# A change to a kernel

A Trainium2 kernel in Tile for eight cores. Each change is traced through the code before it is run; then its result is given, and at the end why.

## The reference

~~~python
import math
import jax, jax.numpy as jnp
from jax import lax
import numpy as np
D_MODEL = 2048
BATCH = 1
SEQ = 512
DEPTH = 1
CHUNK = 64
LEFT_CHUNKS = 8
BAND = LEFT_CHUNKS + 1
MIX_WIDTH = D_MODEL
ATTN_WIDTH = MIX_WIDTH // 2
POOL_WIDTH = MIX_WIDTH - ATTN_WIDTH
HEAD_DIM = 128
N_HEADS = ATTN_WIDTH // HEAD_DIM
REL_CLIP = 128
POOL_WINDOWS = (2, 4, 8, 16)
N_POOL_GROUPS = len(POOL_WINDOWS)
POOL_GROUP = POOL_WIDTH // N_POOL_GROUPS
IN_WIDTH = 3 * ATTN_WIDTH + POOL_WIDTH
D_FF = 5632
CONV_WIDTH = 3
NORM_EPS = 1e-6
kernel_name = "hybrid_chunked_attn_multiscale_pool_convffn"
def rms_norm(x, g):
    xf = x.astype(jnp.float32)
    y = xf * lax.rsqrt(jnp.mean(xf * xf, axis=-1, keepdims=True) + NORM_EPS)
    return (y * g.astype(jnp.float32)).astype(x.dtype)
def _band_bias_index():
    q_pos = np.arange(CHUNK) + LEFT_CHUNKS * CHUNK
    k_pos = np.arange(BAND * CHUNK)
    rel = np.clip(q_pos[:, None] - k_pos[None, :], -REL_CLIP, REL_CLIP)
    return (rel + REL_CLIP).astype(np.int32)
def chunked_attention(q, k, v, rel_bias):
    B, S, H, Dh = q.shape
    N = S // CHUNK
    qc = q.reshape(B, N, CHUNK, H, Dh)
    pad = ((0, 0), (LEFT_CHUNKS * CHUNK, 0), (0, 0), (0, 0))
    kc = jnp.pad(k, pad).reshape(B, N + LEFT_CHUNKS, CHUNK, H, Dh)
    vc = jnp.pad(v, pad).reshape(B, N + LEFT_CHUNKS, CHUNK, H, Dh)
    scale = 1.0 / math.sqrt(Dh)
    scores = jnp.concatenate(
        [jnp.einsum('bnqhd,bnkhd->bnhqk', qc, kc[:, j:j + N],
                    preferred_element_type=jnp.float32) for j in range(BAND)],
        axis=-1) * scale
    bias = rel_bias.astype(jnp.float32)[:, _band_bias_index()]
    scores = scores + bias[None, None]
    key_chunk = np.repeat(np.arange(BAND), CHUNK)
    valid = (jnp.arange(N)[:, None] + key_chunk[None, :]) >= LEFT_CHUNKS
    scores = jnp.where(valid[None, :, None, None, :], scores, jnp.float32(-1e30))
    probs = jax.nn.softmax(scores, axis=-1).astype(v.dtype)
    out = 0.0
    for j in range(BAND):
        out = out + jnp.einsum('bnhqk,bnkhd->bnqhd',
                               probs[..., j * CHUNK:(j + 1) * CHUNK], vc[:, j:j + N])
    return out.reshape(B, S, H, Dh)
def multiscale_pool(u, pool_w, pool_scale):
    B, S, _ = u.shape
    uf = u.astype(jnp.float32)
    cs = jnp.cumsum(uf, axis=1)
    pos_count = jnp.arange(1, S + 1, dtype=jnp.float32)
    groups = []
    for g, w in enumerate(POOL_WINDOWS):
        sl = slice(g * POOL_GROUP, (g + 1) * POOL_GROUP)
        csg = cs[..., sl]
        shifted = jnp.pad(csg, ((0, 0), (w, 0), (0, 0)))[:, :S]
        count = jnp.minimum(pos_count, jnp.float32(w))[None, :, None]
        groups.append((csg - shifted) / count - uf[..., sl])
    pooled = jnp.stack(groups, axis=2).astype(u.dtype)
    mixed = jnp.einsum('bsgc,gcd->bsgd', pooled, pool_w).reshape(B, S, POOL_WIDTH)
    return mixed * pool_scale
def causal_dwconv(u, conv_w, conv_b):
    S = u.shape[1]
    up = jnp.pad(u, ((0, 0), (CONV_WIDTH - 1, 0), (0, 0)))
    out = conv_b
    for t in range(CONV_WIDTH):
        out = out + up[:, t:t + S] * conv_w[t]
    return out
def setup_float32(seed: int = 0) -> dict:
    key = jax.random.key(0)
    ks = jax.random.split(key, 16)
    f32 = jnp.float32
    nrm = lambda k, shape, s: jax.random.normal(k, shape, f32) * s
    gain = lambda k, n: 1.0 + 0.02 * jax.random.normal(k, (DEPTH, n), f32)
    return {
        "x": nrm(ks[0], (BATCH, SEQ, D_MODEL), 1.0),
        "pre_mix_g": gain(ks[1], D_MODEL),
        "w_in": nrm(ks[2], (DEPTH, D_MODEL, IN_WIDTH), D_MODEL ** -0.5),
        "rel_bias": nrm(ks[3], (DEPTH, N_HEADS, 2 * REL_CLIP + 1), 0.1),
        "pool_w": nrm(ks[4], (DEPTH, N_POOL_GROUPS, POOL_GROUP, POOL_GROUP), POOL_GROUP ** -0.5),
        "pool_scale": gain(ks[5], POOL_WIDTH),
        "w_o": nrm(ks[6], (DEPTH, MIX_WIDTH, D_MODEL), MIX_WIDTH ** -0.5),
        "post_mix_g": gain(ks[7], D_MODEL),
        "pre_ffn_g": gain(ks[8], D_MODEL),
        "w_up": nrm(ks[9], (DEPTH, D_MODEL, 2 * D_FF), D_MODEL ** -0.5),
        "conv_w": nrm(ks[10], (DEPTH, CONV_WIDTH, 2 * D_FF), CONV_WIDTH ** -0.5),
        "conv_b": nrm(ks[11], (DEPTH, 2 * D_FF), 0.01),
        "w_down": nrm(ks[12], (DEPTH, D_FF, D_MODEL), D_FF ** -0.5),
        "post_ffn_g": gain(ks[13], D_MODEL),
    }
def reference_float32(x, pre_mix_g, w_in, rel_bias, pool_w, pool_scale, w_o, post_mix_g,
              pre_ffn_g, w_up, conv_w, conv_b, w_down, post_ffn_g):
    B, S, _ = x.shape
    for l in range(DEPTH):
        h = rms_norm(x, pre_mix_g[l])
        z = h @ w_in[l]
        q = z[..., :ATTN_WIDTH].reshape(B, S, N_HEADS, HEAD_DIM)
        k = z[..., ATTN_WIDTH:2 * ATTN_WIDTH].reshape(B, S, N_HEADS, HEAD_DIM)
        v = z[..., 2 * ATTN_WIDTH:3 * ATTN_WIDTH].reshape(B, S, N_HEADS, HEAD_DIM)
        u = z[..., 3 * ATTN_WIDTH:]
        a = chunked_attention(q, k, v, rel_bias[l]).reshape(B, S, ATTN_WIDTH)
        p = multiscale_pool(u, pool_w[l], pool_scale[l])
        m = jnp.concatenate([a, p], axis=-1) @ w_o[l]
        x = x + rms_norm(m, post_mix_g[l])
        h = rms_norm(x, pre_ffn_g[l])
        up = causal_dwconv(h @ w_up[l], conv_w[l], conv_b[l])
        y = (jax.nn.gelu(up[..., :D_FF], approximate=True) * up[..., D_FF:]) @ w_down[l]
        x = x + rms_norm(y, post_ffn_g[l])
    return x
_drawn_inputs = setup_float32
def setup_float32(seed=0):
    import zlib
    import numpy as np
    out = dict(_drawn_inputs(seed))
    spreads = {}
    factors = {'pre_mix_g': 3.249,
     'rel_bias': 5.425,
     'pool_scale': 3.342,
     'post_mix_g': 3.428,
     'pre_ffn_g': 3.434,
     'conv_b': 6.831,
     'post_ffn_g': 4.813}
    for name, (base, spread) in spreads.items():
        noise = np.random.default_rng([zlib.crc32(name.encode()), seed]).standard_normal(out[name].shape)
        drawn = base * np.exp(spread * noise) if base else spread * noise
        out[name] = __import__('jax').numpy.asarray(drawn.astype(out[name].dtype))
    for name, factor in factors.items():
        out[name] = (out[name] * factor).astype(out[name].dtype)
    return out
def setup_inputs():
    return {k: jnp.asarray(v).astype(jnp.bfloat16) for k, v in setup_float32(0).items()}
def reference(**inputs):
    out = reference_float32(**{k: v.astype(jnp.float32) for k, v in inputs.items()})
    return jax.tree.map(lambda v: v.astype(jnp.bfloat16), out)
~~~

## The kernel

This version passes the check below.

~~~python
import concourse.bass as bass
from concourse import mybir
from concourse.masks import make_identity
AF = mybir.ActivationFunctionType
OP = mybir.AluOpType
BF = mybir.dt.bfloat16
F32 = mybir.dt.float32
I32 = mybir.dt.int32
AX = mybir.AxisListType.X
GROUPS = [list(range(8))]
NT = 4
T = 128
D = 2048
FF = 5632
FC = 704
EPS = 1e-6
def input_shard_spec():
    c8 = ("core_a", "core_b", "hbm")
    return {
        "rel_bias": (None, c8, None),
        "w_o": (None, None, c8),
        "w_down": (None, None, c8),
        "post_mix_g": (None, c8),
        "pre_ffn_g": (None, c8),
        "post_ffn_g": (None, c8),
    }
def kernel(tc, ins, outs):
    nc = tc.nc
    out = outs[0]
    x = ins["x"]
    from contextlib import ExitStack
    with ExitStack() as es:
        cst = es.enter_context(tc.sbuf_pool(name="cst", bufs=1))
        wk = es.enter_context(tc.sbuf_pool(name="wk", bufs=2))
        dram = es.enter_context(tc.tile_pool(name="dram", bufs=1, space=bass.MemoryType.DRAM))
        pp = es.enter_context(tc.psum_pool(name="pp", bufs=1))
        def ps(tag, bufs, dt=F32, n=512):
            return pp.tile([128, n], dt, name=tag, tag=tag, bufs=bufs)
        from concourse.mybir import EngineType as ET
        es.enter_context(tc.manual_schedule(engines={ET.PE, ET.Activation, ET.DVE, ET.Pool, ET.SP}))
        xs = [cst.tile([128, D], BF, name=f"x{t}", tag=f"x{t}") for t in range(NT)]
        win = cst.tile([128, 16, 4, 128], BF, name="win", tag="win")
        xo = [cst.tile([128, 256], BF, name=f"xo{t}") for t in range(NT)]
        wo = cst.tile([128, 16, 256], BF, name="wo")
        wop = cst.tile([128, 8, 256], BF, name="wop")
        pwx = cst.tile([128, 2, 8, 256], BF, name="pwx", tag="actall1")
        wupa = cst.tile([128, 16, 2, 256], BF, name="wupa")
        wupb = cst.tile([128, 16, 2, 448], BF, name="wupb")
        wuph = cst.tile([128, 16, 2, 64], BF, name="wuph")
        wdn = cst.tile([128, 44, 256], BF, name="wdn")
        ga_r = cst.tile([16, 128], BF, name="ga_r")
        gb_r = cst.tile([10, 128], BF, name="gb_r")
        cr = cst.tile([8, FC], BF, name="cr")
        g1b = cst.tile([128, 256], BF, name="g1b")
        g3b = cst.tile([128, 256], BF, name="g3b")
        bx = cst.tile([1, 512], BF, name="bx")
        hk = cst.tile([128, 256], BF, name="hk")
        bxd = dram.tile([1, 512], BF, name="bxd")
        dss = [cst.tile([128, 1], F32, name=f"dss{t}") for t in range(NT)]
        zs = [cst.tile([128, 512], BF, name=f"z{t}") for t in range(NT)]
        qTs = [cst.tile([128, T], BF, name=f"qT{t}") for t in range(NT)]
        kT = cst.tile([128, NT * T], BF, name="kT")
        xTs = [cst.tile([128, 16, T], BF, name=f"xT{t}", tag=f"xT{t}") for t in range(NT)]
        apT = [cst.tile([128, 2, T], BF, name=f"apT{t}") for t in range(NT)]
        apall = [cst.tile([128, 8, 2, T], BF, name=f"apall{t}", tag=f"x{t}") for t in range(NT)]
        st = [cst.tile([128, 3], F32, name=f"st{t}") for t in range(NT)]
        stall = [cst.tile([128, 9, 3], F32, name=f"stall{t}") for t in range(NT)]
        mgs = [cst.tile([128, 256], F32, name=f"mg{t}") for t in range(NT)]
        h2s = [cst.tile([128, 2, T + 2], BF, name=f"h2s{t}") for t in range(NT)]
        h2all = [cst.tile([128, 8, 2, T + 2], BF, name=f"h2all{t}", tag=f"xT{t}" if t < 3 else "h2all3") for t in range(NT)]
        x2 = [cst.tile([128, 256], F32, name=f"x2_{t}") for t in range(NT)]
        acts = [cst.tile([128, 5, T], BF, name=f"acts{t}") for t in range(NT)]
        acth = [cst.tile([64, T], BF, name=f"acth{t}") for t in range(NT)]
        actall = [cst.tile([128, 8, 5, T], BF, name=f"actall{t}", tag=("win", "actall1")[t % 2]) for t in range(NT)]
        acthall = [cst.tile([128, 8, T], BF, name=f"acthall{t}", tag=f"acthall{t % 2}") for t in range(NT)]
        s2 = [cst.tile([128, 1], F32, name=f"s2_{t}") for t in range(NT)]
        s2all = [cst.tile([128, 9, 1], F32, name=f"s2all{t}") for t in range(NT)]
        osl = [cst.tile([128, 256], BF, name=f"osl{t}") for t in range(NT)]
        oall = [cst.tile([128, 8, 256], BF, name=f"oall{t}", tag=f"x{t}") for t in range(NT)]
        ident = cst.tile([128, 128], BF, name="ident")
        anti = cst.tile([128, 128], BF, name="anti")
        ones = cst.tile([1, 128], BF, name="ones")
        m1 = cst.tile([1, 128], BF, name="m1")
        m2 = cst.tile([1, 128], BF, name="m2")
        mhalf = cst.tile([128, 1], F32, name="mhalf")
        band = cst.tile([128, 3, 128], BF, name="band")
        gaT = cst.tile([128, 16], F32, name="gaT")
        gbT = cst.tile([128, 10], F32, name="gbT")
        prT = cst.tile([128, 40], F32, name="prT")
        prH = cst.tile([128, 4], F32, name="prH")
        rstds = [cst.tile([128, 1], F32, name=f"rstd{t}") for t in range(NT)]
        warm = cst.tile([1, 8], F32, name="warm")
        def load_x(t):
            nc.sync.dma_start(out=xs[t][:], in_=x[0, t * T:(t + 1) * T, :])
        nc.sync.dma_start(out=ga_r[:], in_=ins["pre_mix_g"][0, :].rearrange("(k p) -> k p", p=128))
        load_x(0)
        load_x(1)
        load_x(2)
        pid = nc.sync.partition_id()
        wsrc = ins["w_in"][0, :, :].rearrange("(k p) (s c) -> p k s c", p=128, s=4)
        for k0, k1 in ((0, 4), (4, 8), (8, 12), (12, 14), (14, 16)):
            for s in range(4):
                nc.sync.dma_start(out=win[:, k0:k1, s, :],
                                  in_=wsrc[:, k0:k1, s, bass.ds(pid * 128, 128)])
        load_x(3)
        nc.sync.dma_start(out=gb_r[0:2, :], in_=ins["pre_ffn_g"][0, :].rearrange("(k p) -> k p", p=128))
        nc.sync.dma_start(out=gb_r[2:10, :], in_=ins["pool_scale"][0, :].rearrange("(k p) -> k p", p=128))
        nc.sync.dma_start(out=cr[0:6, :], in_=ins["conv_w"][0].rearrange("t (v c) -> (t v) c", v=2)[:, bass.ds(pid * FC, FC)])
        nc.sync.dma_start(out=cr[6:8, :], in_=ins["conv_b"][0].rearrange("(v c) -> v c", v=2)[:, bass.ds(pid * FC, FC)])
        late = []
        def load(out, in_):
            d = nc.sync.dma_start(out=out, in_=in_)
            if len(late) >= 3:
                tc.add_manual_dep(d.ins, late[-3].ins.name,
                                  mybir.DependencyInfo(mybir.DependencyClass.Sync, mybir.DependencyReason.DATA),
                                  reason="keep the DMA queue short")
            late.append(d)
        pwsrc = ins["pool_w"][0].rearrange("g (h p) d -> p (g h) d", p=128)
        for b in range(2):
            load(pwx[:, 0, b * 4:b * 4 + 4, :], pwsrc[:, b * 4:b * 4 + 4, :])
        wosrc = ins["w_o"][0].rearrange("(k p) c -> p k c", p=128)
        for k0 in range(8, 16, 4):
            load(wo[:, k0:k0 + 4, :], wosrc[:, k0:k0 + 4, :])
        for k0 in range(0, 8, 4):
            load(wo[:, k0:k0 + 4, :], wosrc[:, k0:k0 + 4, :])
        load(g1b[:], ins["post_mix_g"][0:1, :].broadcast_to([128, 256]))
        for t in range(NT):
            load(xo[t][:], x[0, t * T:(t + 1) * T, bass.ds(pid * 256, 256)])
        usrc = ins["w_up"][0].rearrange("(k p) (v c) -> p k v c", p=128, v=2)
        for k0 in range(0, 16, 4):
            for v in range(2):
                load(wupa[:, k0:k0 + 4, v, :], usrc[:, k0:k0 + 4, v, bass.ds(pid * FC, 256)])
        for k0 in range(0, 16, 2):
            for v in range(2):
                load(wupb[:, k0:k0 + 2, v, :], usrc[:, k0:k0 + 2, v, bass.ds(pid * FC + 256, 448)])
        load(g3b[:], ins["post_ffn_g"][0:1, :].broadcast_to([128, 256]))
        wds = ins["w_down"][0]
        wdr = wds.rearrange("(r f) c -> r f c", r=8)
        for r in range(8):
            load(wdn[:, r * 5:(r + 1) * 5, :], wdr[r, 0:640, :].rearrange("(j p) c -> p j c", p=128))
        for h in range(2):
            load(wdn[h * 64:(h + 1) * 64, 40:44, :],
                 wds.rearrange("(q h f) c -> h f q c", q=4, h=2)[h, 640:704, :, :])
        nc.gpsimd.dma_start(out=bx[0:1, 0:257], in_=ins["rel_bias"][0, :, :])
        make_identity(nc, ident[:])
        nc.vector.memset(warm[:], 0.0)
        nc.scalar.activation(out=warm[:, 0:1], in_=warm[:, 1:2], func=AF.Exp)
        nc.gpsimd.memset(anti[:], 0.0)
        nc.gpsimd.affine_select(out=anti[:], in_=anti[:], compare_op=OP.not_equal, fill=1.0, base=-127,
                                pattern=[[1, 128]], channel_multiplier=1)
        lag_i = wk.tile([128, 2, 128], I32, name="lag_i", bufs=1)
        pos_i = wk.tile([128, 128], I32, name="pos_i", bufs=1)
        nc.gpsimd.iota(lag_i[:], pattern=[[128, 2], [1, 128]], base=0, channel_multiplier=-1)
        nc.gpsimd.iota(pos_i[:], pattern=[[1, 128]], base=1, channel_multiplier=0)
        nc.gpsimd.tensor_copy(out=bx[0:1, 257:512], in_=bx[0:1, 256:257].broadcast_to([1, 255]))
        nc.gpsimd.dma_start(out=bxd[:], in_=bx[:])
        bxa = bxd[:]
        nc.gpsimd.dma_start(out=hk[:], in_=bass.AP(bxa.tensor, bxa.offset + 1, [[1, 128], [1, 256]]))
        nc.vector.memset(mhalf[:], -0.5)
        nc.vector.memset(ones[:], 1.0)
        nc.vector.memset(m1[:], 0.0)
        nc.vector.memset(m1[:, 0:64], 1.0)
        nc.vector.memset(m2[:], 0.0)
        nc.vector.memset(m2[:, 64:128], -1e30)
        nc.vector.memset(h2s[0][:, :, 0:2], 0.0)
        wtab = wk.tile([128, 4], F32, name="wtab", bufs=1)
        for g, w in enumerate((2, 4, 8, 16)):
            nc.vector.memset(wtab[:, g:g + 1], float(w))
        for t in range(NT):
            nc.vector.memset(stall[t][:, 8, :], 0.0)
            nc.vector.memset(stall[t][:, 8, 0:1], EPS)
            nc.vector.memset(s2all[t][:, 8, :], EPS)
        pid_v = nc.vector.partition_id()
        def bands():
            wv = wk.tile([128, 1], F32, name="wv", bufs=1)
            wr = wk.tile([128, 1], F32, name="wr", bufs=1)
            lag = mgs[0][:].rearrange("p (b f) -> p b f", b=2)
            msk = mgs[1][:].rearrange("p (b f) -> p b f", b=2)
            pos = mgs[2][:, 0:128]
            nc.vector.tensor_copy(out=wv[:], in_=wtab[:, bass.ds(pid_v // 2, 1)])
            nc.vector.reciprocal(out=wr[:], in_=wv[:])
            nc.vector.tensor_copy(out=lag, in_=lag_i[:])
            nc.vector.tensor_copy(out=pos, in_=pos_i[:])
            nc.vector.tensor_scalar(out=msk, in0=lag, scalar1=wv[:], scalar2=None, op0=OP.is_lt)
            nc.vector.scalar_tensor_tensor(out=msk, in0=lag, scalar=0.0, in1=msk, op0=OP.is_ge, op1=OP.mult)
            nc.vector.tensor_scalar(out=pos, in0=pos, scalar1=wv[:], scalar2=None, op0=OP.min)
            nc.vector.reciprocal(out=pos, in_=pos)
            nc.vector.tensor_tensor(out=pos, in0=pos, in1=msk[:, 0, :], op=OP.mult)
            nc.vector.tensor_tensor(out=band[:, 0, :], in0=pos, in1=ident[:], op=OP.subtract)
            nc.vector.scalar_tensor_tensor(out=band[:, 1, :], in0=msk[:, 0, :], scalar=wr[:], in1=ident[:],
                                           op0=OP.mult, op1=OP.subtract)
            nc.vector.tensor_scalar(out=band[:, 2, :], in0=msk[:, 1, :], scalar1=wr[:], scalar2=None, op0=OP.mult)
        def rsqrt(y, v):
            nc.gpsimd.tensor_tensor(out=y, in0=v, in1=mhalf[:], op=OP.pow)
        class Sends:
            def __init__(self, stream, outs_):
                self.es = ExitStack()
                self.cc = self.es.enter_context(tc.collective(replica_groups=GROUPS, sems=len(outs_), stream=stream,
                                                              shared_outs=[d for o in outs_ for d in o]))
                self.free = list(self.cc.sems)
            def send(self, *pairs):
                sem = self.free.pop(0)
                tot = 0
                for d, s, p in pairs:
                    tot += self.cc.remote_dma_broadcast_einops(d, s, remote_sem=sem, repeat=p)
                self.cc.wait_inc(sem, tot, acquire=[d for d, _, _ in pairs])
            def close(self):
                assert not self.free
                self.es.close()
        def sumsq(t):
            nc.scalar.activation(out=wuph[:].rearrange("p k v c -> p (k v c)"), in_=xs[t][:], func=AF.Square, scale=float(D) ** -0.5, accum_out=dss[t][:])
        def rstd_a(t):
            nc.vector.tensor_scalar(out=dss[t][:], in0=dss[t][:], scalar1=EPS, scalar2=None, op0=OP.add)
            rsqrt(rstds[t][:], dss[t][:])
        def xpose(t, hh):
            tp = ps("tr", 2, BF, 1024)
            for k in range(8):
                nc.tensor.transpose(tp[:, k * 128:(k + 1) * 128],
                                    xs[t][:, (hh * 8 + k) * 128:(hh * 8 + k + 1) * 128], ident[:])
            nc.vector.tensor_tensor(out=xTs[t][:, hh * 8:(hh + 1) * 8, :],
                                    in0=tp[:].rearrange("p (k f) -> p k f", k=8),
                                    in1=gaT[:, hh * 8:(hh + 1) * 8].unsqueeze(2).broadcast_to([128, 8, 128]),
                                    op=OP.mult)
        def zmm(t, zp, ks):
            for k in ks:
                nc.tensor.matmul(zp[:], lhsT=xTs[t][:, k, :], rhs=win[:, k, :, :].rearrange("p s c -> p (s c)"),
                                 start=(k == 0), stop=(k == 15))
        def zevac(t, zp):
            nc.scalar.activation(out=zs[t][:], in_=zp[:], func=AF.Copy, scale=rstds[t][:])
        def qk(t):
            tq = ps("tr", 2, BF, 1024)
            nc.tensor.transpose(tq[:, 0:128], zs[t][:, 0:128], ident[:])
            nc.tensor.transpose(tq[:, 128:256], zs[t][:, 128:256], ident[:])
            nc.vector.tensor_scalar(out=qTs[t][:], in0=tq[:, 0:128], scalar1=128.0 ** -0.5, scalar2=None, op0=OP.mult)
            nc.vector.tensor_copy(out=kT[:, t * T:(t + 1) * T], in_=tq[:, 128:256])
        def scores(t):
            n = (t + 1) * T
            sp = ps("big", 3)
            nc.tensor.matmul(sp[:, 0:n], lhsT=qTs[t][:], rhs=kT[:, 0:n], start=True, stop=False)
            if t >= 1:
                nc.tensor.matmul(sp[:, (t - 1) * T:t * T], lhsT=hk[:, 128:256], rhs=anti[:], start=False, stop=False)
            if t >= 2:
                nc.tensor.matmul(sp[:, 0:(t - 1) * T], lhsT=ones[:], rhs=bx[0:1, 256:256 + (t - 1) * T],
                                 start=False, stop=False)
            nc.tensor.matmul(sp[:, t * T:n], lhsT=m1[:], rhs=m2[:], start=False, stop=False)
            nc.tensor.matmul(sp[:, t * T:n], lhsT=hk[:, 0:128], rhs=anti[:], start=False, stop=True)
            return sp
        def softmax(t, sp):
            n = (t + 1) * T
            nmx = wk.tile([128, 1], F32, name="nmx")
            nc.vector.reduce_max(out=nmx[:], in_=sp[:, 0:n], axis=AX, negate=True)
            pr = wk.tile([128, 512], BF, name="pr", bufs=3)
            ssum = wk.tile([128, 1], F32, name="ssum", bufs=3)
            nc.scalar.activation(out=pr[:, 0:n], in_=sp[:, 0:n], func=AF.Exp, bias=nmx[:], accum_out=ssum[:])
            return pr, ssum
        def normp(t, pr, ssum):
            n = (t + 1) * T
            nc.vector.reciprocal(out=ssum[:], in_=ssum[:])
            nc.vector.tensor_scalar(out=pr[:, 0:n], in0=pr[:, 0:n], scalar1=ssum[:], scalar2=None, op0=OP.mult)
        def pv(t, pr):
            n = (t + 1) * T
            tp = ps("tr", 2, BF, 1024)
            for j in range(t + 1):
                nc.tensor.transpose(tp[:, j * T:(j + 1) * T], pr[:, j * T:(j + 1) * T], ident[:])
            pT = wk.tile([128, 512], BF, name="pT")
            nc.vector.tensor_copy(out=pT[:, 0:n], in_=tp[:, 0:n])
            return pT
        def pv2(t, pT):
            op = ps("acc", 3)
            for j in range(t + 1):
                nc.tensor.matmul(op[:, 0:128], lhsT=zs[j][:, 256:384], rhs=pT[:, j * T:(j + 1) * T],
                                 start=(j == 0), stop=(j == t))
            nc.scalar.copy(out=apT[t][:, 0, :], in_=op[:, 0:128])
        def pooled(t):
            op = ps("acc", 3)
            nc.tensor.matmul(op[:, 0:T], lhsT=zs[t][:, 384:512], rhs=band[:, 0 if t == 0 else 1, :], start=True,
                             stop=(t == 0))
            if t:
                nc.tensor.matmul(op[:, 0:T], lhsT=zs[t - 1][:, 384:512], rhs=band[:, 2, :], start=False, stop=True)
            nc.scalar.copy(out=apT[t][:, 1, :], in_=op[:, 0:T])
        def pool_t(i):
            tp = ps("tr", 2, BF, 1024)
            for q in range(4):
                b = i * 4 + q
                for h in range(2):
                    nc.tensor.transpose(tp[:, q * 256 + h * 128:q * 256 + (h + 1) * 128],
                                        pwx[:, 0, (b // 2) * 2 + h, (b % 2) * 128:(b % 2 + 1) * 128], ident[:])
            for q in range(4):
                b = i * 4 + q
                nc.scalar.activation(out=pwx[:, 1, b, :], in_=tp[:, q * 256:(q + 1) * 256], func=AF.Copy,
                                     scale=gbT[:, 2 + b:3 + b])
        def pool_o(g):
            op = ps("big", 3)
            for h in range(2):
                for dh in range(2):
                    nc.tensor.matmul(op[:, h * 256:(h + 1) * 256], lhsT=pwx[:, 1, g * 2 + dh, h * 128:(h + 1) * 128],
                                     rhs=wo[:, 8 + g * 2 + dh, :], start=(dh == 0), stop=(dh == 1))
            nc.vector.tensor_copy(out=wop[:, g * 2:g * 2 + 2, :], in_=op[:].rearrange("p (h c) -> p h c", h=2))
        def params():
            tp = ps("tr", 2, BF, 1024)
            for j in range(5):
                nc.tensor.transpose(tp[:, j * 8:(j + 1) * 8], cr[:, j * 128:(j + 1) * 128], ident[0:8, 0:8])
            nc.tensor.transpose(tp[0:64, 40:48], cr[:, 640:704], ident[0:8, 0:8])
            nc.tensor.transpose(tp[:, 48:58], gb_r[:], ident[0:10, 0:10])
            nc.vector.tensor_copy(out=gbT[:], in_=tp[:, 48:58])
            nc.vector.tensor_copy(out=prT[:], in_=tp[:, 0:40])
            hv = tp[0:64, 40:48].rearrange("p (i v) -> p i v", v=2)
            for v in range(2):
                nc.vector.tensor_copy(out=prH[v * 64:(v + 1) * 64, :], in_=hv[:, :, v])
        def mix(t):
            mp = ps("acc", 3)
            for r in range(8):
                nc.tensor.matmul(mp[:, 0:256], lhsT=apall[t][:, r, 0, :], rhs=wo[:, r, :], start=(r == 0), stop=False)
                nc.tensor.matmul(mp[:, 0:256], lhsT=apall[t][:, r, 1, :], rhs=wop[:, r, :], start=False, stop=(r == 7))
            junk = wk.tile([128, 256], BF, name="junka")
            junkb = wk.tile([128, 256], BF, name="junkb")
            nc.vector.tensor_tensor(out=mgs[t][:], in0=mp[:, 0:256], in1=g1b[:], op=OP.mult)
            nc.scalar.activation(out=junk[:], in_=mp[:, 0:256], func=AF.Square, scale=float(D) ** -0.5,
                                 accum_out=st[t][:, 0:1])
            nc.vector.scalar_tensor_tensor(out=junkb[:], in0=mgs[t][:], scalar=2.0 / D, in1=xo[t][:], op0=OP.mult,
                                           op1=OP.mult, accum_out=st[t][:, 1:2])
            junkc = wk.tile([128, 256], BF, name="junka")
            nc.scalar.activation(out=junkc[:], in_=mgs[t][:], func=AF.Square, scale=float(D) ** -0.5,
                                 accum_out=st[t][:, 2:3])
        def h2calc(t):
            sm = wk.tile([128, 3], F32, name="sm")
            nc.vector.tensor_reduce(out=sm[:], in_=stall[t][:].rearrange("p r s -> p s r"), axis=AX, op=OP.add)
            r1 = wk.tile([128, 1], F32, name="r1")
            rsqrt(r1[:], sm[:, 0:1])
            q = wk.tile([128, 1], F32, name="q")
            nc.gpsimd.tensor_scalar(out=q[:], in0=sm[:, 2:3], scalar1=r1[:], scalar2=sm[:, 1:2], op0=OP.mult, op1=OP.add)
            v2 = wk.tile([128, 1], F32, name="vc")
            nc.gpsimd.tensor_scalar(out=v2[:], in0=q[:], scalar1=r1[:], scalar2=dss[t][:], op0=OP.mult, op1=OP.add)
            r2 = wk.tile([128, 1], F32, name="r2")
            rsqrt(r2[:], v2[:])
            nc.vector.scalar_tensor_tensor(out=x2[t][:], in0=mgs[t][:], scalar=r1[:], in1=xo[t][:], op0=OP.mult,
                                           op1=OP.add)
            h2 = wk.tile([128, 256], BF, name="h2")
            nc.vector.tensor_scalar(out=h2[:], in0=x2[t][:], scalar1=r2[:], scalar2=None, op0=OP.mult)
            return h2
        def h2send(t, h2):
            tp = ps("tr", 2, BF, 1024)
            for j in range(2):
                nc.tensor.transpose(tp[:, j * 128:(j + 1) * 128], h2[:, j * 128:(j + 1) * 128], ident[:])
            nc.scalar.activation(out=h2s[t][:, 0, 2:T + 2], in_=tp[:, 0:128], func=AF.Copy, scale=gbT[:, 0:1])
            nc.vector.tensor_scalar(out=h2s[t][:, 1, 2:T + 2], in0=tp[:, 128:256], scalar1=gbT[:, 1:2], scalar2=None,
                                    op0=OP.mult)
            if t:
                nc.vector.tensor_copy(out=h2s[t][:, :, 0:2], in_=h2s[t - 1][:, :, T:T + 2])
            B.send((h2all[t][:], h2s[t][:], "R p j f -> S p R j f"))
        def conv(up, col, dst):
            nc.scalar.activation(out=dst, in_=up[:, 2:T + 2], func=AF.Identity, scale=col(2), bias=col(3))
            nc.vector.scalar_tensor_tensor(out=dst, in0=up[:, 1:T + 1], scalar=col(1), in1=dst, op0=OP.mult, op1=OP.add)
            nc.vector.scalar_tensor_tensor(out=dst, in0=up[:, 0:T], scalar=col(0), in1=dst, op0=OP.mult, op1=OP.add)
        def up_lhsT(k, v, j):
            if j < 2:
                return wupa[:, k, v, j * 128:(j + 1) * 128]
            return wupb[:, k, v, (j - 2) * 128:(j - 1) * 128]
        def up_mm(t, lhs):
            hv = h2all[t][:].rearrange("p r j f -> p (r j) f")
            u = ps("acc", 3)
            for k in range(16):
                nc.tensor.matmul(u[:, 0:T + 2], lhsT=lhs(k), rhs=hv[:, k, :], start=(k == 0), stop=(k == 15))
            return u
        def up_pair(t, j):
            cs = []
            for v in range(2):
                u = up_mm(t, lambda k: up_lhsT(k, v, j))
                c = wk.tile([128, T], F32, name=f"cv{v}", bufs=2)
                conv(u, lambda i: prT[:, j * 8 + i * 2 + v:j * 8 + i * 2 + v + 1], c[:])
                cs.append(c)
            g = wk.tile([128, T], F32, name="gel", bufs=2)
            nc.scalar.activation(out=g[:], in_=cs[0][:], func=AF.Gelu_apprx_tanh)
            nc.vector.tensor_tensor(out=acts[t][:, j, :], in0=g[:], in1=cs[1][:], op=OP.mult)
        def up_half(t):
            u = up_mm(t, lambda k: wuph[:, k, :, :].rearrange("p v c -> p (v c)"))
            c = wk.tile([128, T], F32, name="cvh", bufs=2)
            conv(u, lambda i: prH[:, i:i + 1], c[:])
            g = wk.tile([64, T], F32, name="gelh", bufs=2)
            nc.scalar.activation(out=g[:], in_=c[0:64, :], func=AF.Gelu_apprx_tanh)
            vv = wk.tile([64, T], F32, name="vvh", bufs=2)
            nc.scalar.copy(out=vv[:], in_=c[64:128, :])
            nc.vector.tensor_tensor(out=acth[t][:], in0=g[:], in1=vv[:], op=OP.mult)
        def act_outs(t):
            return [actall[t][:], acthall[t][0:64, :, :]]
        def o_outs(t):
            return [[s2all[t][:, 0:8, :]], [oall[t][:]]]
        def send_act(B, t):
            B.send((actall[t][:], acts[t][:], "R p j f -> S p R j f"),
                   (acthall[t][0:64, :, :], acth[t][:], "R p f -> S p R f"))
        def merge_half(t):
            nc.vector.tensor_copy(out=acthall[t][64:128, 0::2, :], in_=acthall[t][0:64, 1::2, :])
        ygs = {}
        def down(B, t):
            yp = ps("acc", 3)
            for r in range(8):
                for j in range(5):
                    nc.tensor.matmul(yp[:, 0:256], lhsT=actall[t][:, r, j, :], rhs=wdn[:, r * 5 + j, :],
                                     start=(r == 0 and j == 0), stop=False)
            for q in range(4):
                nc.tensor.matmul(yp[:, 0:256], lhsT=acthall[t][:, 2 * q, :], rhs=wdn[:, 40 + q, :], start=False,
                                 stop=(q == 3))
            junk = wk.tile([128, 256], BF, name="junka")
            nc.scalar.activation(out=junk[:], in_=yp[:, 0:256], func=AF.Square, scale=float(D) ** -0.5,
                                 accum_out=s2[t][:])
            yg = wk.tile([128, 256], F32, name="yg")
            nc.vector.tensor_tensor(out=yg[:], in0=yp[:, 0:256], in1=g3b[:], op=OP.mult)
            ygs[t] = yg
            B.send((s2all[t][:, 0:8, :], s2[t][:], "R p s -> S p R s"))
        def finish(B, t):
            sm = wk.tile([128, 1], F32, name="sm2")
            nc.vector.tensor_reduce(out=sm[:], in_=s2all[t][:].rearrange("p r s -> p s r"), axis=AX, op=OP.add)
            r3 = wk.tile([128, 1], F32, name="r3")
            rsqrt(r3[:], sm[:])
            nc.vector.scalar_tensor_tensor(out=osl[t][:], in0=ygs[t][:], scalar=r3[:], in1=x2[t][:], op0=OP.mult,
                                           op1=OP.add)
            B.send((oall[t][:], osl[t][:], "R p f -> S p R f"))
            nc.sync.dma_start(out=out[0, t * T:(t + 1) * T, :], in_=oall[t][:].rearrange("p r f -> p (r f)"))
        tp = ps("tr", 2, BF, 1024)
        nc.tensor.transpose(tp[:, 0:16], ga_r[:], ident[0:16, 0:16])
        nc.vector.tensor_copy(out=gaT[:], in_=tp[:, 0:16])
        for t in range(3):
            sumsq(t)
            xpose(t, 0)
            xpose(t, 1)
        for t in range(3):
            rstd_a(t)
        bands()
        zps = [ps("big", 3) for _ in range(3)]
        for k0, k1 in ((0, 4), (4, 8), (8, 12), (12, 14)):
            for t in range(3):
                zmm(t, zps[t], range(k0, k1))
        zmm(0, zps[0], range(14, 16))
        zevac(0, zps[0])
        zmm(1, zps[1], range(14, 16))
        zevac(1, zps[1])
        zmm(2, zps[2], range(14, 16))
        qk(0)
        zevac(2, zps[2])
        sp0 = scores(0)
        qk(1)
        s0 = softmax(0, sp0)
        pooled(0)
        sp1 = scores(1)
        qk(2)
        normp(0, *s0)
        s1 = softmax(1, sp1)
        pT0 = pv(0, s0[0])
        sp2 = scores(2)
        pv2(0, pT0)
        B = Sends("a", [[apall[t][:]] for t in range(NT)] + [[stall[t][:, 0:8, :]] for t in range(NT)]
                  + [[h2all[t][:]] for t in range(NT)])
        def send_ap(t):
            B.send((apall[t][:], apT[t][:], "R p j f -> S p R j f"))
        def send_st(t):
            B.send((stall[t][:, 0:8, :], st[t][:], "R p s -> S p R s"))
        send_ap(0)
        params()
        pooled(1)
        normp(1, *s1)
        s2_ = softmax(2, sp2)
        pT1 = pv(1, s1[0])
        pool_t(0)
        pooled(2)
        pv2(1, pT1)
        send_ap(1)
        normp(2, *s2_)
        pool_t(1)
        pT2 = pv(2, s2_[0])
        pool_o(0)
        pool_o(1)
        pv2(2, pT2)
        send_ap(2)
        sumsq(3)
        xpose(3, 0)
        pool_o(2)
        xpose(3, 1)
        pool_o(3)
        rstd_a(3)
        mix(0)
        send_st(0)
        zp3 = ps("big", 3)
        zmm(3, zp3, range(0, 8))
        mix(1)
        send_st(1)
        zmm(3, zp3, range(8, 16))
        zevac(3, zp3)
        mix(2)
        send_st(2)
        qk(3)
        h20 = h2calc(0)
        sp3 = scores(3)
        s3 = softmax(3, sp3)
        pooled(3)
        normp(3, *s3)
        h21 = h2calc(1)
        h2send(0, h20)
        pT3 = pv(3, s3[0])
        pv2(3, pT3)
        nc.scalar.activation(out=warm[:, 0:1], in_=warm[:, 1:2], func=AF.Gelu_apprx_tanh)
        send_ap(3)
        h22 = h2calc(2)
        h2send(1, h21)
        up_pair(0, 0)
        h2send(2, h22)
        up_pair(0, 1)
        mix(3)
        send_st(3)
        up_pair(1, 0)
        up_pair(1, 1)
        h23 = h2calc(3)
        up_pair(2, 0)
        h2send(3, h23)
        B.close()
        up_pair(2, 1)
        up_pair(3, 0)
        up_pair(3, 1)
        nc.vector.tensor_copy(out=wuph[:], in_=wupb[:, :, :, 384:448])
        for j in range(2, 5):
            up_pair(0, j)
        up_half(0)
        B3 = Sends("c", [act_outs(0), act_outs(1)] + o_outs(0))
        send_act(B3, 0)
        for j in range(2, 5):
            up_pair(1, j)
        merge_half(0)
        up_half(1)
        send_act(B3, 1)
        down(B3, 0)
        for j in range(2, 5):
            up_pair(2, j)
            if j == 3:
                finish(B3, 0)
                B3.close()
        merge_half(1)
        up_half(2)
        B4 = Sends("d", [act_outs(2)] + o_outs(1))
        send_act(B4, 2)
        down(B4, 1)
        for j in range(2, 5):
            up_pair(3, j)
            if j == 3:
                finish(B4, 1)
                B4.close()
        merge_half(2)
        up_half(3)
        B5 = Sends("e", [act_outs(3)] + o_outs(2) + o_outs(3))
        send_act(B5, 3)
        down(B5, 2)
        merge_half(3)
        finish(B5, 2)
        down(B5, 3)
        finish(B5, 3)
        B5.close()
~~~

## The check

Each version is built for the chip and then run in the instruction-level simulator with its race detector on. The run must end, and the outputs must be finite and agree with the reference within bounds. A version can fail by a data race, a semaphore race, a deadlock, NaN or inf, wrong values, a read of memory that it has not written, or a refusal by the build. The simulator fills memory that was never written with NaN and refuses most reads of bytes that still belong to an earlier tile. Tile gives a tile its slot at its first write; tiles of one tag take their slots in the order in which the code first writes them, while other ready work may be reordered; a deadlock over slots is found when the kernel is built.

## Change 1, to the kernel above

~~~diff
--- before.py
+++ after.py
@@ -40,13 +40,13 @@
         es.enter_context(tc.manual_schedule(engines={ET.PE, ET.Activation, ET.DVE, ET.Pool, ET.SP}))
         xs = [cst.tile([128, D], BF, name=f"x{t}", tag=f"x{t}") for t in range(NT)]
         win = cst.tile([128, 16, 4, 128], BF, name="win", tag="win")
-        xo = [cst.tile([128, 256], BF, name=f"xo{t}") for t in range(NT)]
+        xoa = cst.tile([128, NT, 256], BF, name="xoa")
+        xo = [xoa[:, t, :] for t in range(NT)]
         wo = cst.tile([128, 16, 256], BF, name="wo")
         wop = cst.tile([128, 8, 256], BF, name="wop")
         pwx = cst.tile([128, 2, 8, 256], BF, name="pwx", tag="actall1")
         wupa = cst.tile([128, 16, 2, 256], BF, name="wupa")
         wupb = cst.tile([128, 16, 2, 448], BF, name="wupb")
-        wuph = cst.tile([128, 16, 2, 64], BF, name="wuph")
         wdn = cst.tile([128, 44, 256], BF, name="wdn")
         ga_r = cst.tile([16, 128], BF, name="ga_r")
         gb_r = cst.tile([10, 128], BF, name="gb_r")
@@ -62,7 +62,8 @@
         kT = cst.tile([128, NT * T], BF, name="kT")
         xTs = [cst.tile([128, 16, T], BF, name=f"xT{t}", tag=f"xT{t}") for t in range(NT)]
         apT = [cst.tile([128, 2, T], BF, name=f"apT{t}") for t in range(NT)]
-        apall = [cst.tile([128, 8, 2, T], BF, name=f"apall{t}", tag=f"x{t}") for t in range(NT)]
+        apall = [cst.tile([128, 8, 2, T], BF, name=f"apall{t}", tag=f"x{t}" if t < 3 else "apall3") for t in range(NT)]
+        wuph = cst.tile([128, 16, 2, 64], BF, name="wuph", tag="apall3")
         st = [cst.tile([128, 3], F32, name=f"st{t}") for t in range(NT)]
         stall = [cst.tile([128, 9, 3], F32, name=f"stall{t}") for t in range(NT)]
         mgs = [cst.tile([128, 256], F32, name=f"mg{t}") for t in range(NT)]
@@ -118,14 +119,14 @@
         pwsrc = ins["pool_w"][0].rearrange("g (h p) d -> p (g h) d", p=128)
         for b in range(2):
             load(pwx[:, 0, b * 4:b * 4 + 4, :], pwsrc[:, b * 4:b * 4 + 4, :])
+        nc.sync.dma_start(out=xoa[:], in_=x[0].rearrange("(t p) c -> p t c", p=128)[:, :, bass.ds(pid * 256, 256)])
+        nc.sync.dma_start(out=g1b[:], in_=ins["post_mix_g"][0:1, :].broadcast_to([128, 256]))
+        nc.sync.dma_start(out=g3b[:], in_=ins["post_ffn_g"][0:1, :].broadcast_to([128, 256]))
         wosrc = ins["w_o"][0].rearrange("(k p) c -> p k c", p=128)
         for k0 in range(8, 16, 4):
             load(wo[:, k0:k0 + 4, :], wosrc[:, k0:k0 + 4, :])
         for k0 in range(0, 8, 4):
             load(wo[:, k0:k0 + 4, :], wosrc[:, k0:k0 + 4, :])
-        load(g1b[:], ins["post_mix_g"][0:1, :].broadcast_to([128, 256]))
-        for t in range(NT):
-            load(xo[t][:], x[0, t * T:(t + 1) * T, bass.ds(pid * 256, 256)])
         usrc = ins["w_up"][0].rearrange("(k p) (v c) -> p k v c", p=128, v=2)
         for k0 in range(0, 16, 4):
             for v in range(2):
@@ -133,14 +134,14 @@
         for k0 in range(0, 16, 2):
             for v in range(2):
                 load(wupb[:, k0:k0 + 2, v, :], usrc[:, k0:k0 + 2, v, bass.ds(pid * FC + 256, 448)])
-        load(g3b[:], ins["post_ffn_g"][0:1, :].broadcast_to([128, 256]))
         wds = ins["w_down"][0]
         wdr = wds.rearrange("(r f) c -> r f c", r=8)
-        for r in range(8):
+        def load_wdn():
+          for r in range(8):
             load(wdn[:, r * 5:(r + 1) * 5, :], wdr[r, 0:640, :].rearrange("(j p) c -> p j c", p=128))
-        for h in range(2):
-            load(wdn[h * 64:(h + 1) * 64, 40:44, :],
-                 wds.rearrange("(q h f) c -> h f q c", q=4, h=2)[h, 640:704, :, :])
+          for h in range(2):
+              load(wdn[h * 64:(h + 1) * 64, 40:44, :],
+                   wds.rearrange("(q h f) c -> h f q c", q=4, h=2)[h, 640:704, :, :])
         nc.gpsimd.dma_start(out=bx[0:1, 0:257], in_=ins["rel_bias"][0, :, :])
         make_identity(nc, ident[:])
         nc.vector.memset(warm[:], 0.0)
@@ -208,7 +209,7 @@
                 assert not self.free
                 self.es.close()
         def sumsq(t):
-            nc.scalar.activation(out=wuph[:].rearrange("p k v c -> p (k v c)"), in_=xs[t][:], func=AF.Square, scale=float(D) ** -0.5, accum_out=dss[t][:])
+            nc.scalar.activation(out=wdn[:, 0:8, :].rearrange("p k c -> p (k c)"), in_=xs[t][:], func=AF.Square, scale=float(D) ** -0.5, accum_out=dss[t][:])
         def rstd_a(t):
             nc.vector.tensor_scalar(out=dss[t][:], in0=dss[t][:], scalar1=EPS, scalar2=None, op0=OP.add)
             rsqrt(rstds[t][:], dss[t][:])
@@ -317,7 +318,7 @@
             nc.vector.tensor_tensor(out=mgs[t][:], in0=mp[:, 0:256], in1=g1b[:], op=OP.mult)
             nc.scalar.activation(out=junk[:], in_=mp[:, 0:256], func=AF.Square, scale=float(D) ** -0.5,
                                  accum_out=st[t][:, 0:1])
-            nc.vector.scalar_tensor_tensor(out=junkb[:], in0=mgs[t][:], scalar=2.0 / D, in1=xo[t][:], op0=OP.mult,
+            nc.vector.scalar_tensor_tensor(out=junkb[:], in0=mgs[t][:], scalar=2.0 / D, in1=xo[t], op0=OP.mult,
                                            op1=OP.mult, accum_out=st[t][:, 1:2])
             junkc = wk.tile([128, 256], BF, name="junka")
             nc.scalar.activation(out=junkc[:], in_=mgs[t][:], func=AF.Square, scale=float(D) ** -0.5,
@@ -333,7 +334,7 @@
             nc.gpsimd.tensor_scalar(out=v2[:], in0=q[:], scalar1=r1[:], scalar2=dss[t][:], op0=OP.mult, op1=OP.add)
             r2 = wk.tile([128, 1], F32, name="r2")
             rsqrt(r2[:], v2[:])
-            nc.vector.scalar_tensor_tensor(out=x2[t][:], in0=mgs[t][:], scalar=r1[:], in1=xo[t][:], op0=OP.mult,
+            nc.vector.scalar_tensor_tensor(out=x2[t][:], in0=mgs[t][:], scalar=r1[:], in1=xo[t], op0=OP.mult,
                                            op1=OP.add)
             h2 = wk.tile([128, 256], BF, name="h2")
             nc.vector.tensor_scalar(out=h2[:], in0=x2[t][:], scalar1=r2[:], scalar2=None, op0=OP.mult)
@@ -476,6 +477,7 @@
         pool_o(2)
         xpose(3, 1)
         pool_o(3)
+        load_wdn()
         rstd_a(3)
         mix(0)
         send_st(0)
~~~

### Trace

1. The hunks in order, with no judgement.
 - `xoa` [128, 4, 256] replaces four `xo` tiles; `xo[t]` becomes the view `xoa[:, t, :]`.
 - `wuph` leaves its own tag.
 - `apall[3]` moves from tag `x3` to `apall3`, and `wuph` joins `apall3`.
 - One DMA fills `xoa`. The `xoa`, `g1b` and `g3b` loads move earlier and use plain `nc.sync.dma_start`, outside `late`.
 - The ten `wdn` loads are wrapped in `load_wdn()`.
 - `sumsq` writes its scratch into `wdn[:, 0:8, :]` instead of `wuph`.
 - `mix` and `h2calc` read `xo[t]` without `[:]`.
 - `load_wdn()` is called after `pool_o(3)`, before `rstd_a(3)`.

2. Space per partition. `xo` was 4 × 256 × 2 = 2048 bytes, and `xoa` is 4 × 256 × 2 = 2048. `wuph` had 16 × 2 × 64 × 2 = 4096 bytes of its own. Now tag `apall3` has max(8 × 2 × 128 × 2, 4096) = 4096 bytes. Tag `x3` still holds `xs[3]` and `oall[3]`, each 4096. The total does not change.

3. Does `xo[t]`, sliced before any write, name the right bytes later? The views are made before the tile has a slot. `bands()` does the same with `lag = mgs[0][:].rearrange(...)`: the view is made before the first write, written through, then read through `in0=lag`. A view is therefore symbolic over its tile. All uses of `xo` are the load, one read in `mix` and one in `h2calc`. The old load is gone and both reads lost their `[:]`, so no name is left over.

4. Is the `xoa` DMA right? `x[0]` is [512, 2048]. `rearrange("(t p) c -> p t c", p=128)` gives row t·128 + p, so the shape is [128, 4, 2048], cut to columns pid·256 to pid·256 + 255. For t = 0, p = 5 it is row 5; for t = 2, row 261; for t = 3, p = 127, row 511. The old code read `x[0, t*T:(t+1)*T, ...]`, the same rows. The destination has its partitions in dim 0 and steps only inside the row, as the Trainium skill's DMA page requires. The innermost run is 512 contiguous bytes. The reads in `mix(0)` and `h2calc(0)` are of the same tile, so they wait for this DMA.

5. `g1b` and `g3b` keep their source and destination expressions; only their place moves. They are read in `mix` and `down`, both later. They do not enter `late`, so `late[-3]` for the next load refers to an earlier `load` DMA on the same SP stream. For the first `wo` load `late` holds two `pwx` entries and no dependency is added; for the second, `late[-3]` is the first `pwx` load. Those edges all point backwards.

6. Scratch in `wdn`. `wdn[:, 0:8, :]` viewed as "p (k c)" is 8 × 256 = 2048 elements, as wide as `xs[t][:]`. It is a contiguous bf16 SBUF output, legal for ScalarE. Could a `sumsq` overwrite weights? The calls are t = 0, 1, 2 near the start and t = 3 after `send_ap(2)`. `load_wdn()` stands after `sumsq(3)`, so all four scratch writes precede every weight load in program order. The loads for r = 0 (blocks 0–4) and r = 1 (blocks 5–9) overlap blocks 0–7. These are write-after-write pairs within one tile between ScalarE and a DMA, and Tile tracks them and emits the wait.

7. Is every block of `wdn` loaded before `down`? r = 0 covers 0–4, r = 3 covers 15–19, r = 7 covers 35–39. The two h loads fill 40–43 on partitions 0–63 and 64–127. `down(B3, 0)` comes much later in the text and reads `r * 5 + j` up to 39 and `40 + q` up to 43. No scratch survives, and the reads depend on the loads.

8. Is `load_wdn` well formed? Its two `for` lines stand at ten spaces, with bodies at twelve and fourteen, which is consistent Python. It closes over `load`, `wdr`, `wds` and `wdn`, all defined before the call. `pid` is not needed.

9. Can SP now block for ever? The first `wdn` load waits on SP for `sumsq(3)`, which needs `xs[3]`. `load_x(3)` is issued on SP far earlier, before `pwx`. On ScalarE, `sumsq(3)` stands behind the evacuations and softmaxes for tiles 0 to 2 and the `pool_t` copies. These need `win`, `cr`, `gb_r`, `pwx` and `hk`, none issued after `load_wdn`. PE's `pool_o(0)` and `pool_o(1)` need `wo`, also loaded earlier. The `late[-3]` edge of the first call points at a `wupb` load, whose destination has no earlier reader. Which engine issues the remote DMAs is not printed. If it is SP, `send_ap(0)` to `send_ap(2)` stand before these loads and `send_st(0)` after, and a peer's readiness for the first three depends on nothing behind its own `load_wdn`. No cycle appears.

10. Tag `apall3`, one slot. `apall[3]`, listed in the `shared_outs` of `B`, comes first in the code; the second is `nc.vector.tensor_copy(out=wuph[:], ...)` after `up_pair(3, 1)`. Does any earlier line still write `wuph`? The only one was `sumsq`, now redirected, so `wuph` cannot take the slot first. The slot passes to `wuph` when `apall[3]` is released: its last reader is `mix(3)`, and the stream that lists it in `shared_outs` ends at `B.close()`. It stands before the copy. DVE's copy needs only PE progress through `mix(3)`, which lies behind it in the order, so no slot deadlock arises.

11. Could a peer's broadcast land in the slot after `wuph` is written? `cc.wait_inc(sem, tot, acquire=...)` counts all arrivals for `apall[3]`, and `mix(3)` reads all eight blocks after that. The local copy waits for `mix(3)`, so no arrival is outstanding.

12. `wuph` is filled by one copy of shape [128, 16, 2, 64] from `wupb[:, :, :, 384:448]`, before `up_half(0)`. Nothing else reads it earlier.

13. Tag `x3`: `xs[3]`, then `oall[3]`. `xs[3]` is last read by `sumsq(3)` and `xpose(3, 1)`; `oall[3]` is first written under `B5`, long after. Dropping the middle tile removes a constraint and adds none. Tags `x0` to `x2` are unchanged.

14. New neighbours. DVE reads `xo[t]` with `mgs[t]`, both starting at partition 0, so the quadrant hazard in the Trainium skill's VectorE page does not apply. In `h2calc` and `mix` shapes stay [128, 256].

15. Weighing. No count, slot order or operand fails. The riskiest new access is the `sumsq` scratch in `wdn`, closed by `load_wdn()` standing after `sumsq(3)` with the overlap tracked inside one tile. Next is the sharing of `apall3`, closed by `mix(3)` before the `wuph` copy. What remains is the unseen internals of the collective. The forecast is that the version should pass.

Verdict before the run: it passes the check (chance of passing: 89 in 100).

### Result

The version passed the check.

## Why change 1 passed

A near version gave wrong values:

~~~text
AssertionError: relative error 3.508553e-01 > 2e-2
assert 0.3508553359347743 < 0.02
~~~

From that version to this one:

~~~diff
--- before.py
+++ after.py
@@ -137,9 +137,10 @@
         wds = ins["w_down"][0]
         wdr = wds.rearrange("(r f) c -> r f c", r=8)
-        for r in range(8):
+        def load_wdn():
+          for r in range(8):
             load(wdn[:, r * 5:(r + 1) * 5, :], wdr[r, 0:640, :].rearrange("(j p) c -> p j c", p=128))
-        for h in range(2):
-            load(wdn[h * 64:(h + 1) * 64, 40:44, :],
-                 wds.rearrange("(q h f) c -> h f q c", q=4, h=2)[h, 640:704, :, :])
+          for h in range(2):
+              load(wdn[h * 64:(h + 1) * 64, 40:44, :],
+                   wds.rearrange("(q h f) c -> h f q c", q=4, h=2)[h, 640:704, :, :])
         nc.gpsimd.dma_start(out=bx[0:1, 0:257], in_=ins["rel_bias"][0, :, :])
         make_identity(nc, ident[:])
@@ -477,4 +478,5 @@
         xpose(3, 1)
         pool_o(3)
+        load_wdn()
         rstd_a(3)
         mix(0)
~~~

The weakest place is the redirected scratch: `sumsq` now writes squares over `wdn[:, 0:8, :]`, a tile that must hold `w_down` weights when `down` runs. The code decides it: Tile keeps program order between overlapping writes of one tile, so the write that stands last in the text supplies the bytes read.

In the near version the `wdn` loads stand near the top, before all four `sumsq` calls. Tile then orders each overlapping `Square` after the loads. Blocks 0 to 7 of 44 end up holding scaled squares of `x`, and `down` multiplies by them through `rhs=wdn[:, r * 5 + j, :]` for r = 0 and for j = 0 to 2 of r = 1. Everything is ordered, written and finite, so no race or NaN is reported, only `relative error 3.508553e-01 > 2e-2`. The message names no line; the two differing hunks pin the place.

Here `load_wdn()` stands after `sumsq(3)`, the last scratch write. The r = 0 and r = 1 loads overwrite all eight blocks, and `down` follows later. In the earlier passing kernel the scratch was `wuph`, which a later `nc.vector.tensor_copy(out=wuph[:], ...)` refilled completely, so early `wdn` loads were safe there. The same copy still fills `wuph` before `up_half(0)`.

On a chip. No chip run of this version is shown, and a pass in the simulator leaves that open.

The trace in hindsight. The forecast was right. Step 6 decided it: all four scratch writes precede every weight load, and the r = 0 and r = 1 loads cover blocks 0 to 7. Step 7 completed it by finding all 44 blocks loaded before `down`. No conclusion is false, but step 10's "needs only PE progress" is too narrow: the copy into `wuph` also reads `wupb`, so it waits for those loads too, which stand on SP far earlier. The recount agrees: 4096 bytes for `apall3`, 2048 for `xoa`, two `late` entries at the first `wo` load. Step 9 rested partly on an unprinted line, the engine that issues the remote DMAs, and steps 10 and 11 on the collective's unprinted hand-over of its buffers. The pass settles in the simulator that the moved SP loads and the shared `apall3` slot neither hang nor race.

To carry over. When scratch output is redirected into a tile that also receives loaded weights, check that every scratch write stands before the loads in program order and that the loads cover every scratch byte; dependency tracking will faithfully keep the wrong order too.
